# A change to a kernel

A Trainium2 kernel in raw Bass. Each change is traced through the code before it is run; then its result is given, and at the end why.

## The inputs

From the reference program:

~~~python
D_MODEL = 1024
BATCH = 1
SEQ = 512
DEPTH = 2
N_A_LAYERS = DEPTH // 2
N_B_LAYERS = DEPTH - N_A_LAYERS
HG_HEADS = 8
HG_DIM = D_MODEL // HG_HEADS
HG_CHUNK = 32
SW_Q_HEADS = 16
SW_KV_HEADS = 4
SW_HEAD_DIM = D_MODEL // SW_Q_HEADS
SW_GROUP = SW_Q_HEADS // SW_KV_HEADS
SW_WINDOW = 128
REL_BUCKETS = 32
REL_MAX_DIST = 128
FFN_DIM = 2816
CONV_WIDTH = 3
ALPHA = (2.0 * DEPTH) ** 0.25
BETA = (8.0 * DEPTH) ** -0.25
LN_EPS = 1e-5
RMS_EPS = 1e-6
DEPTH_2 = 1
HEAD_DIM = 64
MIX_WIDTH = D_MODEL
POOL_WIDTH = MIX_WIDTH // 4
POOL_GROUPS = 4
POOL_GROUP_DIM = POOL_WIDTH // POOL_GROUPS
POOL_WINDOWS = (2, 4, 8, 16)
FOX_WIDTH = MIX_WIDTH // 2
FOX_HEADS = FOX_WIDTH // HEAD_DIM
MEM_HEADS = 4
MEM_WIDTH = MEM_HEADS * HEAD_DIM
N_MEM = 256
Q_BLOCK = 128
EPS = 1e-6
SPLIT_SIZES = (POOL_WIDTH, POOL_WIDTH, FOX_WIDTH, FOX_WIDTH, FOX_WIDTH, FOX_HEADS, FOX_WIDTH, MEM_WIDTH, MEM_WIDTH)
IN_WIDTH = sum(SPLIT_SIZES)
_drawn_inputs = setup_inputs
def setup_inputs(seed=0):
    out = dict(first_inputs(seed))
    for name, value in second_inputs(seed + 1).items():
        if name != "x":
            out[name + "_2"] = value
    return out
def setup_inputs(seed=0):
    import zlib
    import numpy as np
    out = dict(_drawn_inputs(seed))
    spreads = {}
    factors = {'hgrn_lb_logits': 4.292,
     'hgrn_gnorm_w': 8.0,
     'swa_sinks': 8.0,
     'rel_bias': 4.137,
     'ffn_conv_b': 8.0,
     'norm_g_2': 6.59,
     'pool_scale_2': 8.0,
     'fox_q_g_2': 8.0,
     'fox_k_g_2': 8.0,
     'mem_norm_g_2': 8.0,
     'mem_q_g_2': 8.0,
     'mem_k_g_2': 8.0}
    for name, (base, spread) in spreads.items():
        noise = np.random.default_rng([zlib.crc32(name.encode()), seed]).standard_normal(out[name].shape)
        drawn = base * np.exp(spread * noise) if base else spread * noise
        out[name] = __import__('jax').numpy.asarray(drawn.astype(out[name].dtype))
    for name, factor in factors.items():
        out[name] = (out[name] * factor).astype(out[name].dtype)
    return out
~~~

## The kernel

This version passes the check below. Parts that the changes do not touch are left out, as marked.

~~~python
from contextlib import ExitStack
import numpy as np
import concourse.bass as bass
from concourse import mybir
F32 = mybir.dt.float32
F32R = mybir.dt.float32r
U32 = mybir.dt.uint32
ALU = mybir.AluOpType
ACT = mybir.ActivationFunctionType
AX_X = mybir.AxisListType.X
P = 128
D = 1024
KB = D // P
T = 512
TT = T // P
FFN = 2816
FB = FFN // P
DEPTH = 2
HEADS = 8
LEVELS = 7
SWH = 16
MEM = 256
ALPHA = (2.0 * DEPTH) ** 0.25
LN_EPS = 1e-5
RMS_EPS = 1e-6
NEG = -1e30
TINY = 2.0 ** -64
SCALE = 64 ** -0.5
BUCKETS = 32
POOL_WINDOWS = (2, 4, 8, 16)
N_HG = 0
N_HO = N_HG + 16
N_F0 = N_HO + 4
N_D0 = N_F0 + FB
N_KV = N_D0 + FB // 2
N_SQ = N_KV + 2
N_SO = N_SQ + 4
N_F1 = N_SO + 4
N_D1 = N_F1 + FB
N_MEM = N_D1 + FB // 2
N_FG = N_MEM + 2
N_UA = N_FG + 1
N_QM = N_UA + 1
N_GA = N_QM + 1
N_GM = N_GA + 1
N_FX = N_GM + 1
N_OUT = N_FX + 8
N_ALL = N_OUT + 4
PARAMS = [("lb", 16), ("gnorm", 1), ("conv_w", 264), ("conv_b", 88), ("mix_g", 16), ("mix_b", 16),
          ("ffn_g", 16), ("ffn_b", 16), ("norm_g", 8), ("mem_g", 8), ("pool_scale", 2),
          ("fox_qg", 1), ("fox_kg", 1), ("mem_qg", 1), ("mem_kg", 1), ("forget_b", 1)]
CONSTS = [("ident", P), ("mean", P), ("mean64", P), ("causal", P), ("carry", T), ("eps_ln", 1),
          ("eps_rms", 1), ("one", 1), ("inv_count", 2 * T)]
def columns(table):
    at, out = 0, {}
    for name, n in table:
        out[name] = (at, at + n)
        at += n
    return out, at
PCOL, NPAR = columns(PARAMS)
CCOL, NCON = columns(CONSTS)
def build(nc, stream, x_t, mem_t, params, consts, masks, sinks, rel_in, w_pool, out):
    bias_rows = nc.dram_tensor("bias_rows", (P, SWH, 2 * P), F32).ap()
    forget_rows = nc.dram_tensor("forget_rows", (8, T), F32).ap()
# ... lines 65 to 67 left out
    with ExitStack() as ctx:
        def sb(name, shape, dt=F32, scope=ctx):
            return scope.enter_context(nc.sbuf_tensor(name, shape, dt))
        def sem(name):
            return ctx.enter_context(nc.semaphore(name))
        H = sb("H", [P, KB, T])
        with ExitStack() as s:
            PL2 = sb("PL2", [P, 3, 2, T], F32, s)
            PT2 = sb("PT2", [P, 2, 2, T], F32, s)
            TO = sb("TO", [P, T], F32, s)
        AH = sb("AH", [P, KB, T], F32R)
        AL = sb("AL", [P, KB, T], F32R)
        RAW = [sb(f"RAW{s}", [P, 2048]) for s in range(2)]
        WH = [sb(f"WH{s}", [P, 2048], F32R) for s in range(2)]
        WL = [sb(f"WL{s}", [P, 2048], F32R) for s in range(2)]
        PAR = sb("PAR", [P, NPAR])
        CON = sb("CON", [P, NCON])
        MASK = sb("MASK", [P, 8, P])
        SINK = sb("SINK", [P, SWH])
        LB = sb("LB", [P, 4, 8])
        SMALL = sb("SMALL", [P, 4, 3, 4])
        PAD = sb("PAD", [P, 1])
        par = {k: PAR[:, a:b] for k, (a, b) in PCOL.items()}
        con = {k: CON[:, a:b] for k, (a, b) in CCOL.items()}
        CONVW = par["conv_w"].rearrange("p (l t a j) -> p l t a j", l=2, t=3, a=2)
        CONVB = par["conv_b"].rearrange("p (l a j) -> p l a j", l=2, a=2)
        NMAX, SUMS, SNK, RDEN = (SMALL[:, i] for i in range(4))
        with ExitStack() as s:
            sb("OH_HEAD", [P, 2, T], F32, s)
            SQH = sb("SQH", [P, 2, T], F32, s)
            RH = sb("RH", [P, 2, T], F32, s)
            PU = sb("PU", [P, 2, T], F32, s)
            sb("OL_HEAD", [P, 2, T], F32, s)
            PS = sb("PS", [P, 2, T], F32, s)
            PD = sb("PD", [P, 2, T], F32, s)
            TP = sb("TP", [P, T], F32, s)
            WP = sb("WP", [P, 2, P], F32, s)
        with ExitStack() as s:
            OH = sb("OH", [P, KB, T], F32R, s)
            OL = sb("OL", [P, KB, T], F32R, s)
            with ExitStack() as s1:
                one = lambda name: sb(name, [P, 2, T], F32, s1)
                E1, E2, KK, BB, EB, QQ, QI, KD = (one(n) for n in ("E1", "E2", "KK", "BB", "EB", "QQ", "QI", "KD"))
                DD = sb("DD", [P, 2, 2, T], F32, s1)
                QT = sb("QT", [P, 2, 2, T], F32, s1)
                KT_ = sb("KT_", [P, 2, 2, T], F32, s1)
                SS = sb("SS", [P, 2, TT, P], F32, s1)
                VV = sb("VV", [P, TT, 2 * P], F32, s1)
            with ExitStack() as s1:
                REL = sb("REL", [BUCKETS, SWH + 2 * P], F32, s1)
                ROWS = sb("ROWS", [SWH, 2 * P], F32, s1)
                ROWM = sb("ROWM", [SWH, 2 * P], F32, s1)
            with ExitStack() as s1:
                BIAS = sb("BIAS", [P, SWH, 2 * P], F32, s1)
                KT = sb("KT", [P, 2, T], F32, s1)
                VT = sb("VT", [P, TT, 2 * P], F32, s1)
                KC = sb("KC", [P, T], F32, s1)
                VC = sb("VC", [P, TT, P], F32, s1)
                QB = sb("QB", [P, 4, T], F32, s1)
                PL = sb("PL", [P, 3, 4, 2 * P], F32, s1)
                PT = sb("PT", [P, 2, 8, P], F32, s1)
            with ExitStack() as s1:
                MT = sb("MT", [P, KB, MEM], F32, s1)
                MH = sb("MH", [P, KB, MEM], F32R, s1)
                ML = sb("ML", [P, KB, MEM], F32R, s1)
                TN = sb("TN", [P, KB, T], F32, s1)
            with ExitStack() as s1:
                FBC = sb("FBC", [P, 8, T], F32, s1)
                KM = sb("KM", [P, 2, MEM], F32, s1)
                VM = sb("VM", [P, 2, MEM], F32, s1)
                QKN = sb("QKN", [P, 4, 2, T], F32, s1)
                VF = sb("VF", [P, 4, TT, P], F32, s1)
                SG = sb("SG", [P, KB, T], F32, s1)
                QMN = sb("QMN", [P, 2, T], F32, s1)
                FG_ = SG[0:8, 2:6]
        with ExitStack() as s:
            GH = sb("GH", [P, FB, T], F32R, s)
            GL = sb("GL", [P, FB, T], F32R, s)
            with ExitStack() as s1:
                CA = sb("CA", [P, 2, T], F32, s1)
                CB = sb("CB", [P, 2, T], F32, s1)
            with ExitStack() as s1:
                MEAN = sb("MEAN", [P, T], F32, s1)
                VAR = sb("VAR", [P, T], F32, s1)
        with ExitStack() as s:
            sb("BEHIND", [P, 48 * 256], F32, s)
            SQ = sb("SQ", [P, 4, T], F32, s)
            SY = sb("SY", [P, T], F32, s)
            SY2 = sb("SY2", [P, T], F32, s)
        bank = [ctx.enter_context(nc.psum_tensor(f"pair{i}", [P, 2, T], F32)) for i in range(4)]
        def bk(i):
            return bank[i // 2][:, i % 2]
        w_loaded = [sem("w_loaded0"), sem("w_loaded1")]
        w_hi, w_lo, w_used = sem("w_hi"), sem("w_lo"), sem("w_used")
        consts_in, rel_loaded, mem_loaded = sem("consts_in"), sem("rel_loaded"), sem("mem_loaded")
        x_loaded = [sem("x_loaded0"), sem("x_loaded1")]
        a_ready, ah_ready, o_ready, g_ready = sem("a_ready"), sem("ah_ready"), sem("o_ready"), sem("g_ready")
        m_ready, mh_ready = sem("m_ready"), sem("mh_ready")
        rel_mm, rows_made, rows_stored, bias_loaded = (sem(n) for n in ("rel_mm", "rows_made", "rows_stored", "bias_loaded"))
        lb_shifted, lb_exp = sem("lb_shifted"), sem("lb_exp")
        f_soft, f_logsig, f_sig, fg_made, lf_made, b_made = (sem(n) for n in ("f_soft", "f_logsig", "f_sig", "fg_made", "lf_made", "b_made"))
        q_soft, q_logsig, q_sig, q_read = (sem(n) for n in ("q_soft", "q_logsig", "q_sig", "q_read"))
        eb_exp, kd_shifted, kd_exp, kd_made = (sem(n) for n in ("eb_exp", "kd_shifted", "kd_exp", "kd_made"))
        level_shifted, level_exp, level_made, level_mm, level_picked = (
            sem(n) for n in ("level_shifted", "level_exp", "level_made", "level_mm", "level_picked"))
# ... lines 173 to 190 left out
        out_ready, stored = sem("out_ready"), sem("stored")
        def wcols(slot):
            return (WH[slot][:, :].rearrange("p (k c) -> p k c", k=8), WL[slot][:, :].rearrange("p (k c) -> p k c", k=8))
        def wrows(slot):
            return (WH[slot][:, :].rearrange("p (k c) -> p k c", k=2), WL[slot][:, :].rearrange("p (k c) -> p k c", k=2))
        def halves(ap, m):
            return ap.rearrange("p h (n w m) -> p (h n) w m", w=2, m=m)
        SW_UNITS = [("sw", b, (2 * h, 2 * h + 1)) for b in range(4) for h in range(2)]
        LAST_UNITS = [("fox", j, (n,)) for j in range(4) for n in range(TT)] + \
                     [("mem", 4 + b, (2 * h, 2 * h + 1)) for b in range(2) for h in range(2)]
        U_LAST = 2 * len(SW_UNITS)
        def rows_of(unit, buf, slot):
            kind, _, tiles = unit
            if kind == "fox":
                return buf[:, slot, :, 0:(tiles[0] + 1) * P]
            if kind == "mem":
                return buf[:, slot].rearrange("p x (t s) -> p x t s", t=2)
            return buf[:, slot].rearrange("p (x t) s -> p x t s", t=2)
        def per_row(unit, small, slot):
            if unit[0] == "fox":
                return small[:, slot, 0:2]
            return small[:, slot].rearrange("p (x t) -> p x t", t=2)
        def ends_pair(units, i):
            return i >= 0 and (i + 1 == len(units) or units[i + 1][1] != units[i][1])
        block = ctx.enter_context(nc.Block())
        @block.sync
        def _(sp):
            def load(n, slot):
                sp.dma_start(RAW[slot][:, :], stream[n]).then_inc(w_loaded[slot], 16)
            for half in range(2):
                sp.dma_start(H[:, 4 * half:4 * half + 4], x_t[:, 4 * half:4 * half + 4]).then_inc(x_loaded[half], 16)
                load(half, half)
            with sp.Fori(0, (N_ALL - 2) // 2) as i:
                for slot in range(2):
                    sp.wait_ge(w_lo, 2 * i + slot + 1)
                    load(2 * i + (slot + 2), slot)
            if N_ALL % 2:
                sp.wait_ge(w_lo, N_ALL - 2)
                load(N_ALL - 1, (N_ALL - 1) % 2)
        @block.gpsimd
        def _(pool):
            def split_lo(n, slot):
                pool.wait_ge(w_hi, n + 1)
                pool.tensor_tensor(WL[slot][:, :], RAW[slot][:, :], WH[slot][:, :].bitcast(F32),
                                   ALU.subtract).then_inc(w_lo, 1)
            with pool.Fori(0, N_ALL // 2) as i:
                for slot in range(2):
                    split_lo(2 * i + slot, slot)
            if N_ALL % 2:
                split_lo(N_ALL - 1, (N_ALL - 1) % 2)
        @block.tensor
        def _(pe):
            def three(out_, wh, wl, xh, xl, start, stop):
                pe.matmul(out_, wh, xh, start=start, stop=False)
                pe.matmul(out_, wh, xl, start=False, stop=False)
                return pe.matmul(out_, wl, xh, start=False, stop=stop)
            def col_chunk(n, slot, banks, xh, xl, ms=(0, 1), ready=None, w=T, last=True, mid=None, ks=range(KB)):
                if ks[0] == 0:
                    pe.wait_ge(w_lo, n + 1)
                wh, wl = wcols(slot)
                for k in ks:
                    if mid and k == 3:
                        mid()
                    if ready:
                        pe.wait_ge(ready[0], ready[1] + k + 1)
                    for m in ms:
                        mm = three(banks[m][:, 0:w], wh[:, k, m * P:m * P + P], wl[:, k, m * P:m * P + P],
                                   xh[:, k], xl[:, k], k == 0, k == KB - 1)
                if last and ks[-1] == KB - 1:
                    mm.then_inc(w_used, 1)
            def tok_chunk(n, slot, outs, c0, c1, xh, xl, last=True, mid=None, ts=None):
                ts = ts or range(len(outs))
                if ts[0] == 0:
                    pe.wait_ge(w_lo, n + 1)
                wh, wl = wcols(slot)
                for t in ts:
                    if mid and t == 2:
                        mid()
                    for k in range(KB):
                        mm = three(outs[t], xh[:, k, t * P:t * P + P], xl[:, k, t * P:t * P + P],
                                   wh[:, k, c0:c1], wl[:, k, c0:c1], k == 0, k == KB - 1)
                if last and ts[-1] == len(outs) - 1:
                    mm.then_inc(w_used, 1)
            def row_chunk(n, slot, j, xh, xl, first, last, ms=range(8)):
                if ms[0] == 0:
                    pe.wait_ge(w_lo, n + 1)
                wh, wl = wrows(slot)
                for m in ms:
                    for k in range(2):
                        xk = bass.ds(2 * j + k, 1)
                        mm = three(bk(m), wh[:, k, m * P:m * P + P], wl[:, k, m * P:m * P + P],
                                   xh[:, xk].squeeze(1), xl[:, xk].squeeze(1), first and k == 0, last and k == 1)
                    if last and m < 7:
                        mm.then_inc(r_done, 1)
                if ms[-1] == 7:
                    mm.then_inc(w_used, 1)
            def layer_sums(idx):
                def add(b, what, start=False, stop=False):
                    return pe.matmul(bk(b), con["mean"], what, start=start, stop=stop)
                pe.wait_ge(y_added, idx + 1)
# ... lines 291 to 297 left out
                pe.wait_ge(y_ready, 8 * idx + 8)
                add(0, H[:, 7], stop=True).then_inc(y_summed, 1)
                pe.wait_ge(y_squared, 8 * idx + 7)
                add(1, SQ[:, 2])
                pe.wait_ge(y_squared, 8 * idx + 8)
                add(1, SQ[:, 3], stop=True).then_inc(y_summed, 1)
            def early_projection(n0, j, ready, count):
                pe.wait_ge(ready, count)
                row_chunk(n0 + j, (n0 + j) % 2, j, OH, OL, j == 0, False, ms=range(4))
            def out_projection(n0, count):
                pe.wait_ge(o_ready, count)
                for j in range(2):
                    row_chunk(n0 + j, (n0 + j) % 2, j, OH, OL, j == 0, False, ms=range(4, 8))
                for j in (2, 3):
                    row_chunk(n0 + j, (n0 + j) % 2, j, OH, OL, False, j == 3)
            def project_f(it, first=False):
                if not first:
                    pe.wait_ge(v_copied, it)
                col_chunk(N_HG + 4 * it, 0, (bk(0), bk(1)), AH, AL, ready=(a_ready, 0) if first else None)
            def hgrn(it, last):
                n = N_HG + 4 * it
                def level(lv):
                    s = lv % 2
                    if lv >= 2:
                        pe.wait_ge(level_picked, 8 * it + lv - 1)
                    if lv < LEVELS:
                        pe.wait_ge(level_made, 7 * it + lv + 1)
                    for h in range(2):
                        for c in range(TT):
                            cs = slice(c * P, c * P + P)
                            k_, q_ = (KT_[:, s, h, cs], QT[:, s, h, cs]) if lv < LEVELS else (KK[:, h, cs], QQ[:, h, cs])
                            mm = pe.matmul(bk(4 + 2 * s + h)[:, cs], k_, q_, start=True, stop=True)
                    mm.then_inc(level_mm, 1)
                pe.wait_ge(f_logsig, it + 1)
                vouts = [bk(i // 2)[:, 256 * (i % 2):256 * (i % 2) + 256] for i in range(TT)]
                tok_chunk(n + 2, 0, vouts, 0, 256, AH, AL, ts=(0, 1, 2))
                level(0)
                tok_chunk(n + 2, 0, vouts, 0, 256, AH, AL, ts=(3,))
                level(1)
                pe.wait_ge(q_read, it + 1)
                for k in range(6):
                    if k < 4:
                        col_chunk(n + 3, 1, (bk(2), bk(3)), AH, AL, ks=(2 * k, 2 * k + 1))
                    level(2 + k)
                pe.wait_ge(kd_made, it + 1)
                pe.wait_ge(level_picked, 8 * it + 7)
                for h in range(2):
                    for c in range(TT - 1):
                        mm = pe.transpose(bk(4 + h)[:, c * P:c * P + P], KD[:, h, c * P:c * P + P], con["ident"])
                mm.then_inc(kd_turned, 1)
                if not last:
                    project_f(it + 1)
                pe.wait_ge(kd_copied, it + 1)
# ... lines 351 to 364 left out
                mm.then_inc(o_mm, 1)
                def sums():
                    pe.wait_ge(o_squared, it + 1)
                    for h in range(2):
                        mm = pe.matmul(bk(6 + h), con["mean"], DD[:, 0, h], start=True, stop=True)
                    mm.then_inc(o_summed, 1)
                if last:
                    pe.wait_ge(v_copied, 4)
                    pe.wait_ge(gate_read, 4)
                    early_projection(N_HO, 0, o_ready, 2)
                    sums()
                    early_projection(N_HO, 1, o_ready, 4)
                else:
                    pe.wait_ge(gate_read, it + 1)
                    col_chunk(n + 5, 1, (bk(2), bk(3)), AH, AL, mid=sums)
            project_f(0, first=True)
            pe.wait_ge(rel_loaded, 32)
            pe.matmul(bk(7)[0:SWH, 0:2 * P], REL[:, 0:SWH], REL[:, SWH:SWH + 2 * P], start=True, stop=True).then_inc(rel_mm, 1)
            col_chunk(N_HG + 1, 1, (bk(2), bk(3)), AH, AL)
            pe.wait_ge(consts_in, 80)
            with pe.Fori(0, 3) as it:
                hgrn(it, False)
            hgrn(3, True)
            def ffn(layer, n_in, n_down, a_base):
                s0 = n_in % 2
                def pair(j):
                    n = n_in + 2 * j
                    pe.wait_ge(u_read, FB * layer + 2 * j - 1)
                    col_chunk(n, s0, (bk(0), bk(1)), AH, AL)
                    pe.wait_ge(u_read, FB * layer + 2 * j)
                    col_chunk(n + 1, 1 - s0, (bk(2), bk(3)), AH, AL)
# ... lines 396 to 404 left out
                pe.wait_ge(u_read, FB * (layer + 1))
                def down(j, s, first=False, last=False):
                    pe.wait_ge(g_ready, 11 * layer + j + 1)
                    row_chunk(n_down + j, s, j, GH, GL, first, last)
# ... lines 409 to 417 left out
            layer_sums(1)
            def attend(u0, units, query, key, value, PL, PT, pair_free, early=None):
                def keys_of(unit, n):
                    return {"sw": (max(n - 1, 0), min(n + 1, 2)), "fox": (0, n + 1), "mem": (0, 2)}[unit[0]]
# ... lines 422 to 506 left out
            pe.wait_ge(n_squared, 1)
            pe.matmul(bk(7).rearrange("p (t c) -> p t c", t=2), con["mean64"], SQH[:, :, 0:MEM], start=True, stop=True).then_inc(n_summed, 1)
            col_chunk(N_FG, N_FG % 2, (bk(1),), AH, AL, ms=(0,), ready=(a_ready, 32))
            def head_norm(i):
                pe.wait_ge(n_squared, i + 1)
                for x in range(2):
                    mm = pe.matmul(bk(4 + x), con["mean64"], SQH[:, x], start=True, stop=True)
                mm.then_inc(n_summed, 1)
# ... lines 515 to 549 left out
        def _(act):
            def split_hi(n, slot, uses):
                if not (isinstance(n, int) and n >= N_ALL):
                    if not (isinstance(n, int) and n < 2):
                        act.wait_ge(w_used, n - 1)
                    act.wait_ge(w_loaded[slot], 16 * uses)
                    act.activation(WH[slot][:, :], RAW[slot][:, :], ACT.Copy).then_inc(w_hi, 1)
            def split_next(n):
                split_hi(n + 2, n % 2, (n + 2) // 2 + 1)
            def split_loop(b, step, i):
                split_hi(b + 2 + step * i, b % 2, (b + 2) // 2 + 1 + (step // 2) * i)
# ... lines 561 to 576 left out
            def rstd(out_, in_, scale, eps):
                act.activation(out_, in_, ACT.Ln, bias=eps, scale=scale)
                act.drain()
                return act.activation(out_, out_, ACT.Exp, scale=-0.5)
            def softplus(out_, z, done):
                act.activation(out_, z, ACT.Abs)
                act.drain()
                act.activation(out_, out_, ACT.Exp, scale=-1.0)
                act.drain()
                act.activation(out_, out_, ACT.Ln, bias=con["one"]).then_inc(done, 1)
            def exp_of(ap, done):
                act.activation(ap, ap, ACT.Exp).then_inc(done, 1)
            def front_f(it):
                act.wait_ge(w_used, N_HG + 1 + 4 * it)
                softplus(E1[:, :, :], bank[0][:, :, :], f_soft)
                split_loop(N_HG, 4, it)
                act.wait_ge(f_logsig, it + 1)
                exp_of(E1[:, :, :], f_sig)
                act.wait_ge(fg_made, it + 1)
                act.activation(EB[:, :, :], E1[:, :, :], ACT.Ln).then_inc(lf_made, 1)
            def front_q(it):
                act.wait_ge(level_shifted, 7 * it + 1)
                act.activation(DD[:, 0], DD[:, 0], ACT.Exp).then_inc(level_exp, 1)
                act.wait_ge(w_used, N_HG + 2 + 4 * it)
                softplus(E1[:, :, :], bank[1][:, :, :], q_soft)
                act.wait_ge(q_logsig, it + 1)
                exp_of(E1[:, :, :], q_sig)
                split_loop(N_HG + 1, 4, it)
            def decays(it):
                act.wait_ge(b_made, it + 1)
                act.activation(EB[:, :, :], BB[:, :, :], ACT.Exp).then_inc(eb_exp, 1)
                act.wait_ge(kd_shifted, it + 1)
                act.activation(KD[:, :, :], KD[:, :, :], ACT.Exp).then_inc(kd_exp, 1)
            def hgrn(it, last):
                for lv in range(1, LEVELS):
                    act.wait_ge(level_shifted, 7 * it + lv + 1)
                    act.activation(DD[:, lv % 2], DD[:, lv % 2], ACT.Exp).then_inc(level_exp, 1)
                    if lv == 5:
                        split_loop(N_HG + 2, 4, it)
                        act.activation(VV[:, :, :].rearrange("p (a b) c -> p a (b c)", a=2), bank[0][:, :, :], ACT.Copy).then_inc(v_copied, 1)
                act.wait_ge(kd_turned, it + 1)
                act.activation(QT[:, 0, :, 0:3 * P], bank[2][:, :, 0:3 * P], ACT.Copy).then_inc(kd_copied, 1)
                act.wait_ge(w_used, N_HG + 4 + 4 * it)
                softplus(E2[:, :, :], bank[1][:, :, :], gate_soft)
                split_loop(N_HG + 3, 4, it)
                act.wait_ge(gate_logsig, it + 1)
                exp_of(E2[:, :, :], gate_sig)
                if not last:
                    front_f(it + 1)
                act.wait_ge(o_mm, it + 1)
                act.activation(DD[:, 0], bank[2][:, :, :], ACT.Square).then_inc(o_squared, 1)
                if not last:
                    decays(it + 1)
                act.drain()
                act.wait_ge(o_summed, it + 1)
                rstd(DD[:, 1], bank[3][:, :, :], float(D // P), con["eps_rms"]).then_inc(o_rstd, 1)
                if not last:
                    front_q(it + 1)
# ... lines 635 to 642 left out
            def squares(m):
                if m < 0:
                    act.wait_ge(mem_loaded, 16)
                    return
                act.wait_ge(h_ready, m + 1)
                if m >= 4:
                    act.wait_ge(h_summed, m - 3)
                act.activation(SQ[:, m % 4], H[:, m], ACT.Square).then_inc(h_squared, 1)
                act.activation(TN[:, m, 0:MEM], MT[:, m], ACT.Square).then_inc(m_squared, 1)
            def layer_norm(idx, g, b, split, n_last, load=None):
                for m in range(KB):
                    act.wait_ge(y_ready, 8 * idx + m + 1)
# ... lines 655 to 662 left out
                for m in range(KB):
                    act.wait_ge(normed, 8 * idx + m + 1)
                    ins = act.activation(H[:, m], H[:, m], ACT.Identity, bias=b[:, m:m + 1], scale=g[:, m:m + 1])
                    if split:
                        act.drain()
                        act.activation(AH[:, m], H[:, m], ACT.Copy).then_inc(ah_ready, 1)
                    else:
                        ins.then_inc(h_ready, 1)
# ... lines 671 to 692 left out
            def load_bias():
                act.dma_start(BIAS[:, :, :], bias_toeplitz).then_inc(bias_loaded, 16)
            layer_norm(1, par["ffn_g"][:, 0:8], par["ffn_b"][:, 0:8], True, N_D0 + 10, load_bias)
            def attend(u0, units, PL, PT):
                def expo(i):
                    kind, _, tiles = units[i]
                    act.drain()
                    act.wait_ge(l_ready, u0 + i + 1)
                    s = i % 3
                    if kind == "sw":
                        act.activation(SNK[:, s], SNK[:, s], ACT.Exp)
                    rows = rows_of(units[i], PL, s)
                    for r in range(2 * len(tiles)):
                        row = rows[:, r] if kind == "fox" else rows[:, r // 2, r % 2]
                        ins = act.activation(row, row, ACT.Exp, bias=NMAX[:, s, r:r + 1], accum_out=SUMS[:, s, r:r + 1])
                    ins.then_inc(p_exp, 1)
# ... lines 709 to 733 left out
            def load_memory():
                act.dma_start(MT[:, :, :], mem_t).then_inc(mem_loaded, 16)
                act.dma_start(WP[:, :, :], w_pool).then_inc(pool_w_loaded, 16)
# ... lines 737 to 746 left out
            for m in range(KB):
                act.wait_ge(t_made, m + 1)
                act.activation(AH[:, m], TN[:, m], ACT.Copy).then_inc(ah_ready, 1)
            def head_rstd(i, in_, w):
                act.drain()
                act.wait_ge(n_summed, i + 1)
                rstd(RH[:, :, 0:w], in_, 1.0, con["eps_rms"]).then_inc(n_rstd, 1)
# ... lines 754 to 765 left out
            split_next(N_UA)
            act.wait_ge(w_used, N_QM + 1)
            act.activation(SQH[:, :, :], bank[1][:, :, :], ACT.Square).then_inc(n_squared, 1)
            split_next(N_QM)
            head_rstd(1, bank[2][:, :, :], T)
            act.wait_ge(w_used, N_GA + 1)
            act.activation(SG[:, 0:2], bank[0][:, :, :], ACT.Silu).then_inc(sg_made, 1)
            split_next(N_GA)
            act.wait_ge(f_stored, 16)
            act.dma_start(FBC[:, :, :], forget_bcast).then_inc(f_bcast, 16)
            act.wait_ge(w_used, N_GM + 1)
            act.activation(SG[:, 6:8], bank[1][:, :, :], ACT.Silu).then_inc(sg_made, 1)
            split_next(N_GM)
            with act.Fori(0, 4) as j:
                act.preload_act_table_set("natural_log_exp_and_others")
                act.wait_ge(w_used, N_FX + 1 + 2 * j)
                act.activation(SQH[:, :, :], bank[0][:, :, :], ACT.Square).then_inc(n_squared, 1)
                split_loop(N_FX, 2, j)
                head_rstd(j + 2, bank[2][:, :, :], T)
                act.wait_ge(w_used, N_FX + 2 + 2 * j)
                one_j = bass.ds(j, 1)
                act.activation(VF[:, one_j].squeeze(1), bk(2).rearrange("p (t c) -> p t c", t=TT), ACT.Copy).then_inc(fox_v, 1)
# ... lines 788 to 798 left out
        def _(dve):
            def log_sigmoid(ap, z, done):
                dve.scalar_tensor_tensor(ap, z, 0.0, ap, ALU.min, ALU.subtract).then_inc(done, 1)
            for m in range(KB):
                if m % 4 == 0:
                    dve.wait_ge(x_loaded[m // 4], 16)
                dve.tensor_copy(AH[:, m], H[:, m])
                dve.drain()
                dve.tensor_tensor(AL[:, m], H[:, m], AH[:, m].bitcast(F32), ALU.subtract).then_inc(a_ready, 1)
            dve.wait_ge(consts_in, 80)
            lb = par["lb"].rearrange("p (l h) -> p l h", l=2)
            dve.tensor_tensor(LB[:, 0], lb[:, 0], lb[:, 1], ALU.max)
            dve.drain()
            for i in range(2):
                ins = dve.tensor_tensor(LB[:, 2 + i], lb[:, i], LB[:, 0], ALU.subtract)
            ins.then_inc(lb_shifted, 1)
            dve.wait_ge(rel_mm, 1)
            dve.tensor_tensor(ROWS[:, :], bk(7)[0:SWH, 0:2 * P], ROWM[:, :], ALU.add).then_inc(rows_made, 1)
            dve.wait_ge(lb_exp, 1)
# ... lines 818 to 820 left out
            dve.drain()
            dve.tensor_tensor(LB[:, 0], LB[:, 2], LB[:, 1], ALU.mult)
            dve.drain()
            dve.tensor_scalar(LB[:, 1], LB[:, 0], -1.0, 1.0, ALU.mult, ALU.add)
            dve.wait_ge(rows_stored, 16)
            dve.memset(SS[:, :, :, :], 0.0)
            dve.memset(QT[:, :, :, :], 0.0)
            dve.memset(KT_[:, :, :, :], 0.0)
            dve.drain()
            def front_f(it, later):
                dve.wait_ge(f_soft, it + 1)
                log_sigmoid(E1[:, :, :], bank[0][:, :, :], f_logsig)
                dve.wait_ge(f_sig, it + 1)
                for h in range(2):
                    col = bass.ds(2 * it + h, 1)
                    dve.tensor_scalar(E1[:, h], E1[:, h], LB[:, 1, col], LB[:, 0, col], ALU.mult, ALU.add)
                dve.drain()
                dve.tensor_scalar(KK[:, :, :], E1[:, :, :], -1.0, 1.0, ALU.mult, ALU.add)
                dve.drain()
                dve.tensor_scalar(E1[:, :, :], E1[:, :, :], TINY, None, ALU.max).then_inc(fg_made, 1)
                dve.wait_ge(lf_made, it + 1)
                if later:
                    dve.wait_ge(o_mm, it)
                for h in range(2):
                    ins = dve.tensor_tensor_scan(BB[:, h], con["carry"], EB[:, h], 0.0, ALU.mult, ALU.add)
                ins.then_inc(b_made, 1)
                dve.drain()
                B4 = BB[:, :, :].rearrange("p h (c t) -> p (h c) t", t=P)
                dve.tensor_tensor(KD[:, :, :].rearrange("p h (c t) -> p (h c) t", t=P),
                                  B4[:, :, P - 1:P].broadcast_to([P, 8, P]), B4, ALU.subtract).then_inc(kd_shifted, 1)
            def shift(lv):
                m = 64 >> lv
                b4, d4 = halves(BB[:, :, :], m), halves(DD[:, lv % 2], m)
                mid = b4[:, :, 0, m - 1:m].broadcast_to([P, 2 * T // (2 * m), m])
                dve.tensor_tensor(d4[:, :, 1], b4[:, :, 1], mid, ALU.subtract)
                dve.tensor_tensor(d4[:, :, 0], mid, b4[:, :, 0], ALU.subtract).then_inc(level_shifted, 1)
            def front_q(it):
                shift(0)
                dve.drain()
                dve.wait_ge(q_soft, it + 1)
                log_sigmoid(E1[:, :, :], bank[1][:, :, :], q_logsig)
                dve.wait_ge(q_sig, it + 1)
                dve.tensor_tensor(QQ[:, :, :], bank[1][:, :, :], E1[:, :, :], ALU.mult).then_inc(q_read, 1)
            def hgrn(it, last):
                def scale_qk(lv):
                    m = 64 >> lv
                    dve.wait_ge(level_exp, 7 * it + lv + 1)
                    d4 = halves(DD[:, lv % 2], m)
                    dve.tensor_tensor(halves(QT[:, lv % 2], m)[:, :, 1], halves(QQ[:, :, :], m)[:, :, 1], d4[:, :, 1], ALU.mult)
                    dve.tensor_tensor(halves(KT_[:, lv % 2], m)[:, :, 0], halves(KK[:, :, :], m)[:, :, 0], d4[:, :, 0],
                                      ALU.mult).then_inc(level_made, 1)
                def pick(lv):
                    dve.wait_ge(level_mm, 8 * it + lv + 1)
                    dve.memset(PAD[:, :], 0.0)
                    for h in range(2):
                        ins = dve.copy_predicated(SS[:, h], MASK[:, lv:lv + 1].bitcast(U32).broadcast_to([P, TT, P]),
                                                  bk(4 + 2 * (lv % 2) + h).rearrange("p (c t) -> p c t", t=P))
                    ins.then_inc(level_picked, 1)
                for st in range(1, LEVELS + 4):
# ... lines 880 to 882 left out
                    if st < LEVELS:
                        shift(st)
                    if st == 2:
                        dve.wait_ge(eb_exp, it + 1)
                        dve.tensor_tensor(QI[:, :, :], QQ[:, :, :], EB[:, :, :], ALU.mult)
                    if st == 3:
                        dve.wait_ge(kd_exp, it + 1)
                        dve.tensor_tensor(KD[:, :, :], KD[:, :, :], KK[:, :, :], ALU.mult).then_inc(kd_made, 1)
                    if 3 <= st:
                        pick(st - 3)
                    if 2 <= st <= LEVELS:
                        scale_qk(st - 1)
                dve.wait_ge(gate_soft, it + 1)
                log_sigmoid(E2[:, :, :], bank[1][:, :, :], gate_logsig)
                dve.wait_ge(gate_sig, it + 1)
                dve.tensor_tensor(E2[:, :, :], E2[:, :, :], bank[1][:, :, :], ALU.mult).then_inc(gate_read, 1)
                dve.drain()
                dve.wait_ge(kv_mm, it + 1)
                dve.tensor_copy(BB[:, :, 0:P], bank[3][:, :, 0:P])
                for c in range(1, TT - 1):
                    dve.drain()
                    for h in range(2):
                        ins = dve.scalar_tensor_tensor(BB[:, h, c * P:c * P + P], BB[:, h, (c - 1) * P:c * P],
                                                       EB[:, h, c * P + P - 1:c * P + P], bk(6 + h)[:, c * P:c * P + P],
                                                       ALU.mult, ALU.add)
                ins.then_inc(state_made, 1)
                if not last:
                    dve.drain()
                    front_f(it + 1, True)
# ... lines 912 to 919 left out
                for h in range(2):
                    col = bass.ds(2 * it + h, 1)
                    dve.tensor_tensor(OL[:, col].squeeze(1), DD[:, 1, h], OH[:, col].squeeze(1).bitcast(F32), ALU.subtract).then_inc(o_ready, 1)
                dve.drain()
                if not last:
# ... lines 925 to 931 left out
            hgrn(3, True)
            def layer_norm(idx, n_last, split):
                for m in range(KB):
                    if m < 7:
                        dve.wait_ge(r_done, 7 * idx + m + 1)
                    else:
                        dve.wait_ge(w_used, n_last + 1)
                    dve.scalar_tensor_tensor(H[:, m], H[:, m], ALPHA, bk(m), ALU.mult, ALU.add).then_inc(y_ready, 1)
                    if 1 <= m <= 5:
# ... lines 941 to 957 left out
                dve.drain()
                dve.tensor_scalar(VAR[:, :], VAR[:, :], 0.0, None, ALU.max).then_inc(var_made, 1)
                def centre(m):
                    dve.tensor_tensor(H[:, m], H[:, m], MEAN[:, :], ALU.subtract)
                def low(m):
                    dve.wait_ge(ah_ready, 8 * idx + m + 1)
                    dve.tensor_tensor(AL[:, m], H[:, m], AH[:, m].bitcast(F32), ALU.subtract).then_inc(a_ready, 1)
                centre(0)
                centre(1)
# ... lines 967 to 977 left out
            def ffn(layer, n_in):
                def conv(out_, src, ab, j):
                    for c in range(2):
                        blk = bass.ds(2 * j + c, 1)
                        tap = [CONVW[:, layer, t, ab, blk] for t in range(3)]
                        dve.tensor_scalar(out_[:, c], src[:, c], tap[2], CONVB[:, layer, ab, blk], ALU.mult, ALU.add)
                    for d in (1, 2):
                        dve.drain()
                        for c in range(2):
                            blk = bass.ds(2 * j + c, 1)
                            ins = dve.scalar_tensor_tensor(out_[:, c, d:T], src[:, c, 0:T - d], CONVW[:, layer, 2 - d, ab, blk],
                                                           out_[:, c, d:T], ALU.mult, ALU.add)
                    return ins
                with dve.Fori(0, FB // 2) as j:
                    dve.drain()
                    dve.wait_ge(w_used, n_in + 1 + 2 * j)
                    conv(CA, bank[0], 0, j).then_inc(u_read, 1)
                    dve.drain()
                    dve.wait_ge(a_silu, 11 * layer + j + 1)
                    dve.wait_ge(w_used, n_in + 2 + 2 * j)
                    conv(CA, bank[1], 1, j).then_inc(u_read, 1)
                    dve.drain()
# ... lines 1000 to 1003 left out
                    dve.drain()
                    dve.tensor_tensor(GL[:, pair], CA[:, :, :], GH[:, pair].bitcast(F32), ALU.subtract).then_inc(g_ready, 1)
            layer_norm(0, N_HO + 3, True)
            ffn(0, N_F0)
# ... lines 1008 to 1029 left out
                def end_pair(i):
                    if ends_pair(units, i):
                        dve.drain()
                        dve.wait_ge(pv_mm, u0 + i + 1)
                        finish(units[i][1])
# ... lines 1035 to 1057 left out
            with dve.Fori(0, 2) as it:
# ... lines 1059 to 1061 left out
                def sw_logits(u, src, dst):
                    bias = BIAS5[:, one_it, :, u[1]].squeeze(1)
                    first = u[2][0] == 0
                    if first:
                        dve.memset(dst[:, :, 0, 0:P], NEG)
                    for t in range(2):
                        lo = P if first and t == 0 else 0
                        dve.scalar_tensor_tensor(dst[:, :, t, lo:], src[:, :, t, lo:], SCALE, bias[:, :, lo:], ALU.mult, ALU.add)
                def sw_finish(b):
                    o = bk(6 + b % 2)
                    col = bass.ds(4 * it + b, 1)
                    dve.tensor_copy(OH[:, col].squeeze(1), o)
                    dve.drain()
                    dve.tensor_tensor(OL[:, col].squeeze(1), o, OH[:, col].squeeze(1).bitcast(F32), ALU.subtract).then_inc(o_ready, 1)
                attend(8 * it, SW_UNITS, PL, sw_logits, sw_finish, lambda b: SINK3[:, one_it, :, b].squeeze(1))
            layer_norm(2, N_SO + 3, True)
# ... lines 1078 to 1083 left out
            for m in range(KB):
                dve.wait_ge(mh_ready, m + 1)
                dve.tensor_tensor(ML[:, m], MT[:, m], MH[:, m].bitcast(F32), ALU.subtract).then_inc(m_ready, 1)
            dve.wait_ge(h_rstd, 1)
            for m in range(KB + 2):
# ... lines 1089 to 1091 left out
                if m >= 2:
                    dve.wait_ge(ah_ready, 24 + m - 1)
                    dve.tensor_tensor(AL[:, m - 2], TN[:, m - 2], AH[:, m - 2].bitcast(F32), ALU.subtract).then_inc(a_ready, 1)
            def head_norm(i, src, gains, out_, w):
                dve.wait_ge(n_rstd, i + 1)
                for x in range(2):
                    ins = dve.scalar_tensor_tensor(out_[:, x, 0:w], src[:, x, 0:w], gains[x], RH[:, x, 0:w], ALU.mult, ALU.mult)
                ins.then_inc(n_made, 1)
            head_norm(0, bank[2], (par["mem_kg"], par["mem_kg"]), KM, MEM)
            dve.wait_ge(w_used, N_FG + 1)
            dve.tensor_scalar(FG_[:, 0], bk(1)[0:8], par["forget_b"][0:8], None, ALU.add)
            dve.drain()
# ... lines 1104 to 1109 left out
            dve.tensor_tensor_scan(FG_[:, 3], con["one"][0:8].broadcast_to([8, T]), FG_[:, 2], 0.0, ALU.mult, ALU.add).then_inc(f_made, 1)
            dve.wait_ge(w_used, N_UA + 1)
            dve.tensor_copy(PU[:, :, :], bank[0][:, :, :]).then_inc(pu_read, 1)
            dve.drain()
            def widen(dst, src, b, lo, d):
                dve.tensor_copy(dst[lo:P, b, 0:d], src[lo:P, b, 0:d])
                dve.tensor_tensor(dst[lo:P, b, d:T], src[lo:P, b, d:T], src[lo:P, b, 0:T - d], ALU.add)
# ... lines 1117 to 1130 left out
            dve.drain()
            dve.tensor_tensor(PD[:, :, :], PD[:, :, :], PU[:, :, :], ALU.subtract).then_inc(pooled, 1)
            head_norm(1, bank[1], (par["mem_qg"], par["mem_qg"]), QMN, T)
            dve.wait_ge(pool_mm, 1)
            dve.wait_ge(sg_made, 1)
            for b in range(2):
# ... lines 1137 to 1139 left out
                dve.drain()
                dve.tensor_tensor(OL[:, b], TP[:, :], OH[:, b].bitcast(F32), ALU.subtract).then_inc(o_ready, 1)
                dve.drain()
            with dve.Fori(0, 4) as j:
                head_norm(j + 2, bank[0], (par["fox_qg"], par["fox_kg"]), QKN[:, bass.ds(j, 1)].squeeze(1), T)
            def last_logits(u, src, dst):
                kind, b, tiles = u
                if kind == "mem":
                    dve.tensor_scalar(dst, src, SCALE, None, ALU.mult)
                    return
                w = (tiles[0] + 1) * P
                dve.scalar_tensor_tensor(dst, src, SCALE, FBC[:, 2 * b:2 * b + 2, 0:w], ALU.mult, ALU.subtract)
                dve.drain()
                diag = dst[:, :, w - P:w]
                dve.tensor_tensor(diag, diag, con["causal"].unsqueeze(1).broadcast_to([P, 2, P]), ALU.add)
            def gated(b):
                dve.tensor_tensor(TO[:, :], bk(6 + b % 2), SG[:, 2 + b], ALU.mult)
                dve.drain()
                dve.tensor_copy(OH[:, 2 + b], TO[:, :])
                dve.drain()
                dve.tensor_tensor(OL[:, 2 + b], TO[:, :], OH[:, 2 + b].bitcast(F32), ALU.subtract).then_inc(o_ready, 1)
            dve.wait_ge(f_bcast, 16)
            dve.wait_ge(sg_made, 6)
            attend(U_LAST, LAST_UNITS, PL2, last_logits, gated, None)
            dve.drain()
            for m in range(KB):
                if m < 7:
                    dve.wait_ge(r_done, 28 + m + 1)
                else:
                    dve.wait_ge(w_used, N_ALL)
                dve.tensor_tensor(H[:, m], H[:, m], bk(m), ALU.add).then_inc(out_ready, 1)
def col_chunks(w, cols):
    out = []
    for parts in cols:
        c = np.concatenate([w[:, a:b] for a, b in parts], axis=1)
        if c.shape[1] < 256:
            c = np.concatenate([c, np.zeros((c.shape[0], 256 - c.shape[1]), c.dtype)], axis=1)
        out.append(c.reshape(8, P, 256).transpose(1, 0, 2).reshape(1, P, 2048))
    return out
def row_chunks(w):
    n = w.shape[0] // 256
    return [w.reshape(n, 2, P, 1024).transpose(0, 2, 1, 3).reshape(n, P, 2048)]
def per_feature(a):
    n = a.shape[-1] // P
    return np.moveaxis(a.reshape(*a.shape[:-1], n, P), -1, 0).reshape(P, -1)
# ... lines 1185 to 1187 left out
    def put(name, v):
        a, b = CCOL[name]
        c[:, a:b] = v
# ... lines 1191 to 1215 left out
def kernel(**inputs):
# ... lines 1217 to 1247 left out
    def twice(v):
        return np.concatenate([v, v]).reshape(P, 1)
# ... lines 1250 to 1278 left out
    args = [nc.dram_tensor(k, v.shape, mybir.dt.from_np(v.dtype), kind="ExternalInput").ap() for k, v in arrays.items()]
    out = nc.dram_tensor("out", (P, KB, T), F32, kind="ExternalOutput").ap()
# ... lines 1281 to 1285 left out
~~~

## The check

Each version is built for the chip and then run in the instruction-level simulator with its race detector on. The run must end, and the outputs must be finite and agree with the reference within bounds. A version can fail by a data race, a semaphore race, a deadlock, NaN or inf, wrong values, a read of memory that it has not written, or a refusal by the build. The simulator fills memory that was never written with NaN and refuses most reads of bytes that still belong to an earlier tile.

## Change 1, to the kernel above

~~~diff
--- before.py
+++ after.py
@@ -233,7 +233,9 @@
                 pool.wait_ge(w_hi, n + 1)
                 pool.tensor_tensor(WL[slot][:, :], RAW[slot][:, :], WH[slot][:, :].bitcast(F32),
                                    ALU.subtract).then_inc(w_lo, 1)
-            with pool.Fori(0, N_ALL // 2) as i:
+            split_lo(0, 0)
+            split_lo(1, 1)
+            with pool.Fori(N_HO // 2, N_ALL // 2) as i:
                 for slot in range(2):
                     split_lo(2 * i + slot, slot)
             if N_ALL % 2:
@@ -827,9 +829,14 @@
             dve.memset(QT[:, :, :, :], 0.0)
             dve.memset(KT_[:, :, :, :], 0.0)
             dve.drain()
+            def split_lo(n, slot):
+                dve.wait_ge(w_hi, n + 1)
+                dve.tensor_tensor(WL[slot][:, :], RAW[slot][:, :], WH[slot][:, :].bitcast(F32),
+                                  ALU.subtract).then_inc(w_lo, 1)
             def front_f(it, later):
                 dve.wait_ge(f_soft, it + 1)
                 log_sigmoid(E1[:, :, :], bank[0][:, :, :], f_logsig)
+                split_lo(4 * it + 2, 0)
                 dve.wait_ge(f_sig, it + 1)
                 for h in range(2):
                     col = bass.ds(2 * it + h, 1)
@@ -861,6 +868,7 @@
                 log_sigmoid(E1[:, :, :], bank[1][:, :, :], q_logsig)
                 dve.wait_ge(q_sig, it + 1)
                 dve.tensor_tensor(QQ[:, :, :], bank[1][:, :, :], E1[:, :, :], ALU.mult).then_inc(q_read, 1)
+                split_lo(4 * it + 3, 1)
             def hgrn(it, last):
                 def scale_qk(lv):
                     m = 64 >> lv
@@ -892,10 +900,14 @@
                         pick(st - 3)
                     if 2 <= st <= LEVELS:
                         scale_qk(st - 1)
+                    if st == LEVELS + 1 and not last:
+                        split_lo(4 * it + 4, 0)
                 dve.wait_ge(gate_soft, it + 1)
                 log_sigmoid(E2[:, :, :], bank[1][:, :, :], gate_logsig)
                 dve.wait_ge(gate_sig, it + 1)
                 dve.tensor_tensor(E2[:, :, :], E2[:, :, :], bank[1][:, :, :], ALU.mult).then_inc(gate_read, 1)
+                if not last:
+                    split_lo(4 * it + 5, 1)
                 dve.drain()
                 dve.wait_ge(kv_mm, it + 1)
                 dve.tensor_copy(BB[:, :, 0:P], bank[3][:, :, 0:P])
~~~

### Trace

1. The hunks, in order.
   - Pool: `split_lo(0, 0)` and `split_lo(1, 1)` stay, and the loop becomes `pool.Fori(N_HO // 2, N_ALL // 2)`. It touches RAW, WH, WL, `w_hi` and `w_lo`.
   - DVE: a new `split_lo(n, slot)` waits on `w_hi`, writes `WL[slot]` and increments `w_lo`.
   - `front_f`: `split_lo(4 * it + 2, 0)` after the log sigmoid.
   - `front_q`: `split_lo(4 * it + 3, 1)` after `q_read`.
   - DVE `hgrn`: `split_lo(4 * it + 4, 0)` at `st == LEVELS + 1`, and `split_lo(4 * it + 5, 1)` after `gate_read`, both only when not last.

2. Is every chunk split exactly once? N_HO is 16 and N_ALL adds up to 115. Pool does 0 and 1. DVE does 2, 3 for it=0, then 4, 5 in trip 0 with 6, 7 from the next `front_f`/`front_q`. A middle trip, it=1, gives 8, 9 and then 10, 11. Trip 2 gives 12, 13, 14, 15. The last call adds none. Pool resumes at 2*8 = 16, runs to 113, and does 114 as the odd one. Each slot equals n % 2. The count is complete, provided the left-out lines call `front_f(0, ...)` and `front_q(0)`, as the existing semaphore counts require.

3. Is the DVE operation legal? All operands are SBUF tiles of [128, 2048], 4 bytes per element, starting at partition 0, so both inputs share a start quadrant. The output is F32R, which DVE already writes in `AL`. No new space is allocated.

4. Can DVE hang on `w_hi`?
   - Chunk 4it+2: ACT's `front_f` runs `split_loop(N_HG, 4, it)` before waiting for `f_logsig`. It needs `w_used` >= 4it+1, and the load needs `w_lo` >= 4it+1. Both precede `f_soft` or follow from earlier splits.
   - Chunk 4it+3: ACT sends `q_sig`, then splits with `w_used` >= 4it+2. The load needs `w_lo` >= 4it+2, already reached.
   - Chunk 4it+4: ACT splits at `lv == 5` with `w_used` >= 4it+3, which is the V chunk. PE needs `f_logsig` >= it+1, `w_lo` >= 4it+3 and the early levels for it. At st=8, DVE has already done shift 6, so ACT is not held by DVE.
   - Chunk 4it+5: ACT splits after the gate softplus and before `gate_logsig`. `w_used` >= 4it+4 is already met. PE's later chunk needs `w_lo` = 4it+6, which this split provides before DVE waits for `kv_mm`.
   No cycle appears in the printed lines.

5. Does `WL[slot]` get overwritten while PE reads it? ACT's `act.wait_ge(w_used, n - 1)` comes before `w_hi` n+1, so chunk n-2 in the same slot is finished. For n=2 this is `w_used` >= 1, chunk 0. RAW and WH are covered by `w_hi` as well. This access is ordered.

6. `w_lo` now has two incrementing engines. Does value n+1 still mean that chunk n is ready? There are two handovers: Pool 1 to DVE 2, and DVE 15 to Pool 16.

7. DVE 15 to Pool 16. Pool waits for `w_hi` >= 17. ACT makes that in `hgrn(3, True)` at `lv == 5`, after `act.wait_ge(level_shifted, 7 * it + lv + 1)`, that is 27. DVE sends that increment from `shift(5)`, behind `split_lo(15, 1)` in its strict FIFO, and each Vector operation starts after the previous pipe has emptied unless it is exempt from being held. Is start order enough for completion? The existing kernel's multi-instruction results with one final `then_inc` use the same in-order increments, but that alone is not proof. A further chain helps: between the two lie a whole run of DVE operations with waits on `level_exp` and `level_mm`. This handover is far the safer of the two.

8. Pool 1 to DVE 2. DVE needs `f_soft` 1 and `w_hi` 3.
   - `f_soft` comes from ACT after `w_used` >= 1, the end of PE's chunk 0.
   - PE's chunk 0 waits for `w_lo` >= 1, which is Pool's chunk 0, and for DVE's `a_ready`.
   - `w_hi` 3 comes from `split_hi(2)`, which waits for `w_used` >= 1 and `w_loaded[0]` 32.
   - That load follows `sp.wait_ge(w_lo, 1)`.
   - Earlier DVE waits are on `x_loaded`, `consts_in`, `rel_mm`, `lb_exp` and `rows_stored`. PE issues `rel_mm` before chunk 1, so it does not imply `w_lo` 2 either.
   Nothing on this path requires Pool's `split_lo(1, 1)` to have finished.

9. Follow the unordered case. Pool completes chunk 0, so `w_lo` is 1. Pool is still in chunk 1. PE finishes chunk 0, ACT makes `w_hi` 3, and DVE finishes chunk 2, making `w_lo` 2. PE's `pe.wait_ge(w_lo, n + 1)` for n=1 is then met by DVE's increment, although `WL[1]` is not written. SP's wait for `w_lo` >= 2 is met too, and `load(3, 1)` can overwrite `RAW[1]` while Pool reads it. In the former version Pool alone counted, so this could not arise.

10. Does likely timing hide it? The Trainium skill's page on GPSIMD gives about 4.5 µs for a two-input fp32 operation at N=2048, while chunk 0 on PE is 48 matmuls of 512 columns. Pool would normally finish chunk 1 first, so the values would probably be correct. The order is still held by duration alone, and a race detector looks for a semaphore chain. Could a hidden ACT line close it? The left-out ACT lines before `front_f(0)` could wait on PE's second chunk only by unusual design, and no printed line suggests one.

11. Weighing: coverage, buffer reuse, legality and progress hold. The first fault is at startup. Pool's increment for chunk 1 and DVE's for chunk 2 are unordered, and the waits for `w_lo` >= 2 on PE and SP can be met by either. The resulting accesses to `WL[1]` and `RAW[1]` are data races only as a consequence. The forecast is a semaphore race on `w_lo`.

Verdict before the run: it fails with a semaphore race (chance of passing: 14 in 100).

### Result

The version failed with a semaphore race.

~~~text
SemaphoreRace: DVE (I-5152) increments semaphore 103:w_lo from 2 to 3 and is not ordered after SP (I-6928)'s wait for it >= 2, which can be met by Pool (I-90) (incremented it to 2) and also by this update: on hardware the wait may pass after either.
~~~

## Trying a fix

Step 9 found this: SP (I-6928)'s wait for 2 guards `load(3, 1)`, Pool (I-90) is chunk 1, DVE (I-5152) chunk 2. DVE must wait for Pool's two increments; step 7's handover at `N_HO`, resting on queue order, gets the matching wait.

~~~diff
--- before.py
+++ after.py
@@ -236,4 +236,5 @@
             split_lo(0, 0)
             split_lo(1, 1)
+            pool.wait_ge(w_lo, N_HO)
             with pool.Fori(N_HO // 2, N_ALL // 2) as i:
                 for slot in range(2):
@@ -830,4 +831,5 @@
             dve.memset(KT_[:, :, :, :], 0.0)
             dve.drain()
+            dve.wait_ge(w_lo, 2)
             def split_lo(n, slot):
                 dve.wait_ge(w_hi, n + 1)
~~~

Each handover now orders the new engine's increments after every earlier one, so no wait on `w_lo` can count a stray increment. The new risk is deadlock. Chunks 0 and 1 need no `w_used`, and ACT likely splits both before `front_f(0)`, with no dependence on later DVE work; DVE reaches 16 without Pool. Left-out ACT lines and a second fault hidden behind the first remain, but a pass is likely. Chance of passing: 86 in 100.

The patched version passed the check.

The run confirms that the two waits together pass; the patched version was not run on a chip. By the rule for counted increments `dve.wait_ge(w_lo, 2)` cures the fault. Neither wait was run alone. "DVE reaches 16 without Pool" holds only from count 2 on: Pool makes counts 1 and 2, and DVE now waits for them. ACT's early order is a guess at left-out lines.

## Why change 1 failed

For a wait for at least a count, another increment is safe when ordered after that wait or after the increments it counted. In change 1 DVE's increment for chunk 2 was ordered neither after SP's wait for 2 nor after Pool's second increment, so Pool's first increment and DVE's could together meet that wait. Before change 1 Pool alone incremented `w_lo`.

On a chip harm is possible. Engines synchronize only through semaphores, as the Trainium skill's overview says. A late Pool would let `load(3, 1)` overwrite `RAW[1]` while it is read, and PE could use unwritten `WL[1]` (not run).

The trace in hindsight. The forecast before the first run was right. Steps 8 and 9 decided it and hold; the message names SP's wait, one of the two in step 9, and the PE wait beside it was exposed in the same way. Recounted: 115 chunks, `w_hi` 17 and `level_shifted` 27 in step 7, 48 matmuls in step 10. Step 7 left the handover from DVE 15 to Pool 16 unproved. No run settles whether it was safe as it stood; the patched version orders it by an explicit wait. In step 5 `w_hi` orders a split's reads only after the writes that they need; the later overwriting of `RAW` rests on SP's wait on `w_lo`, so "buffer reuse" in step 11 did not hold for `RAW[1]`, as step 9 shows. Steps 2 and 10 rested on left-out lines: the calls of `front_f` and `front_q` for it = 0, and ACT's lines before its first `front_f`.

To carry over. When part of the work behind one counting semaphore moves to another engine, check at each handover, for each wait that does not count the new engine's first increment, that this increment is ordered after that wait or after the increments that the wait counts; otherwise make the new engine wait for the old engine's count, or give each engine its own semaphore and rebase the waits.
